# A change to a kernel

A Trainium2 kernel in Tile. Each change is traced through the code before it is run; then its result is given, and at the end why.

## The inputs

From the reference program:

~~~python
D_MODEL = 1024
BATCH = 1
SEQ = 256
DEPTH = 2
HEAD_DIM = 64
NSA_Q_HEADS = 6
NSA_KV_HEADS = 2
NSA_HPG = NSA_Q_HEADS // NSA_KV_HEADS
NSA_WIDTH = NSA_Q_HEADS * HEAD_DIM
N_BRANCH = 3
NSA_KV_COLS = N_BRANCH * 2 * NSA_KV_HEADS * HEAD_DIM
CMP_BLOCK = 32
CMP_STRIDE = 16
CMP_HIDDEN = 64
SEL_BLOCK = 64
SEL_TOP_N = 16
WINDOW = 512
FORCE_SCORE = 1.0e4
GLA_HEADS = 6
GLA_DK = 32
GLA_DV = 64
GLA_WIDTH = GLA_HEADS * GLA_DV
GLA_GATE_RANK = 16
GLA_GATE_NORM = 16.0
GLA_CHUNK = 64
POOL_WINDOWS = (2, 4, 8, 16)
POOL_GROUPS = 4
POOL_GROUP = 64
POOL_WIDTH = POOL_GROUPS * POOL_GROUP
MIX_WIDTH = NSA_WIDTH + GLA_WIDTH + POOL_WIDTH
SPLIT_SIZES = (NSA_WIDTH, NSA_KV_COLS, NSA_Q_HEADS * N_BRANCH,
               GLA_HEADS * GLA_DK, GLA_HEADS * GLA_DK, GLA_WIDTH, GLA_GATE_RANK, GLA_WIDTH,
               POOL_WIDTH)
P_IN = sum(SPLIT_SIZES)
D_FF = 4 * D_MODEL
ROPE_THETA = 500000.0
ROPE_DIM = HEAD_DIM // 4
Q_BLOCK = 128
SEL_Q_BLOCK = 32
LN_EPS = 1e-5
CONV_A = 4
def setup_inputs(seed=0):
    out = dict(first_inputs(seed))
    for name, value in second_inputs(seed + 1).items():
        if name != "x":
            out[name + "_2"] = value
    return out
def setup_inputs(seed=0):
    import zlib
    import numpy as np
    out = dict(_drawn_inputs(seed))
    spreads = {}
    factors = {'gla_b_gate': 8.0,
     'gla_norm_g': 8.0,
     'pool_scale': 8.0,
     'l0_lru_b_a_2': 39.829,
     'l0_lru_b_x_2': 8.0,
     'l0_ffn_conv_b_2': 5.399,
     'l1_ssm_conv_b_2': 7.753,
     'l1_ffn_conv_b_2': 8.0,
     'cmp_pos': 4.088}
    for name, (base, spread) in spreads.items():
        noise = np.random.default_rng([zlib.crc32(name.encode()), seed]).standard_normal(out[name].shape)
        drawn = base * np.exp(spread * noise) if base else spread * noise
        out[name] = __import__('jax').numpy.asarray(drawn.astype(out[name].dtype))
    for name, factor in factors.items():
        out[name] = (out[name] * factor).astype(out[name].dtype)
    return out
~~~

## The kernel

This version passes the check below. Parts that the changes do not touch are left out, as marked.

~~~python
from contextlib import ExitStack
import numpy as np
import concourse.bass as bass
import concourse.tile as tile
from concourse import mybir
F32 = mybir.dt.float32
F32R = mybir.dt.float32r
U32 = mybir.dt.uint32
AF = mybir.ActivationFunctionType
OP = mybir.AluOpType
AX = mybir.AxisListType
PSUM = bass.MemoryType.PSUM
L = 2
D = 1024
T1 = 256
NEG = -1.0e30
ALPHA = float(4.0 ** 0.25)
LN_EPS = 1e-5
WARM = 12
EPS = 1e-6
def _fm_chunks(w, per):
    k, m = w.shape
    n = m // (128 * per)
    a = w.reshape(k // 128, 128, n, per, 128)
    return np.ascontiguousarray(a.transpose(2, 1, 3, 0, 4)).reshape(n, 128, -1)
def _row_chunks(w, nk):
    k, m = w.shape
    a = w.reshape(k // (128 * nk), nk, 128, m)
    return np.ascontiguousarray(a.transpose(0, 2, 1, 3)).reshape(k // (128 * nk), 128, -1)
def _cols(v):
    return np.ascontiguousarray(np.asarray(v).reshape(-1, 128).T)
OFF = np.cumsum([0, 384, 768, 18, 192, 192, 384, 16, 384, 256])
# ... lines 33 to 46 left out
TM, FMC = _w_in_groups()
TMC = [len(g) for g in TM]
# ... lines 49 to 114 left out
def view(ap, off, dims):
    return bass.AP(tensor=ap.tensor, offset=ap.offset + off, ap=[list(ap.ap[0])] + [list(d) for d in dims])
def weights(a):
    def all_(name, piece=1024):
        for i in range(a[name].shape[0]):
            yield name, i, piece
# ... lines 121 to 149 left out
class Kern:
    def __init__(self, ctx, tc, a, vecs, nvec):
        self.ctx, self.tc, self.nc, self.a, self.vecs = ctx, tc, tc.nc, a, vecs
        E = ctx.enter_context
        self.const = E(tc.tile_pool(name="const", bufs=1))
        self.wraw = E(tc.tile_pool(name="wraw", bufs=3))
        self.whl = E(tc.tile_pool(name="whl", bufs=5))
        self.pp = E(tc.tile_pool(name="pp", bufs=1, space=PSUM))
        self.gi = 0
        self.nvec = nvec
        self.epst = {}
        self.order, self.raws = weights(a), []
    def tables(self, name, behind=None):
        with self.tc.issue_after(behind.ins) if behind else ExitStack():
            self.nc.scalar.preload_act_table_set(name)
    def eps(self, v):
        if v not in self.epst:
            t = self.const.tile([128, 1], F32, name=f"c{len(self.epst)}")
            self.nc.vector.memset(t, v)
            self.epst[v] = t
        return self.epst[v]
    def cload(self, name, pool=None, eng=None):
        ap = self.a[name]
        t = (pool or self.const).tile(list(ap.shape), F32, name=name)
        (eng or self.nc.sync).dma_start(t, ap)
        return t
    def v(self, name, k=0, p=128):
        o = self.vecs[name] + k
        return self.vec[0:p, o:o + 1]
    BANKS = {"mm": 2, "a": 2, "b": 1, "c": 1, "d": 2}
    GEMM = ("mm", "mm", "a", "a", "b", "c")
    def bank(self, tag="d"):
        return self.pp.tile([128, 512], F32, tag=tag, bufs=self.BANKS[tag], name=tag)
    def mbank(self):
        return self.bank("mm")
    def gbank(self):
        self.gi += 1
        return self.bank(self.GEMM[self.gi % len(self.GEMM)])
    def wchunk(self, ap, piece=1024):
        key, out = self.ready
        assert key == (ap.tensor.name, ap.offset, piece), (key, ap.tensor.name, ap.offset, piece)
        self.advance()
        return out
    def fetch(self):
        nxt = next(self.order, None)
        if nxt:
            name, i, piece = nxt
            ap = self.a[name][i]
            n = ap.shape[-1]
            raw = self.wraw.tile([128, 2048], F32, tag="raw", name="raw")
            self.dma = self.nc.sync.dma_start(raw[:, :n], ap)
            self.raws.append(((ap.tensor.name, ap.offset, piece), raw, n, piece))
    def advance(self):
# ... lines 203 to 207 left out
        for s in range(0, n, piece):
            h = self.whl.tile([128, 1024], F32R, tag="wh", name="wh")[:, :piece]
            l = self.whl.tile([128, 1024], F32R, tag="wl", name="wl")[:, :piece]
# ... lines 211 to 215 left out
    def warm(self, n, x, behind=None):
        with self.tc.issue_after(behind.ins) if behind else ExitStack():
            d = self.bank()
            for _ in range(n):
                self.nc.tensor.matmul(d[:, 0:128], lhsT=x, rhs=x, start=True, stop=True)
    def mm3(self, out, lh, ll, rh, rl, first, last, **kw):
        mm = self.nc.tensor.matmul
        mm(out, lhsT=lh, rhs=rh, start=first, stop=False, **kw)
        mm(out, lhsT=lh, rhs=rl, start=False, stop=False, **kw)
        self.pe = mm(out, lhsT=ll, rhs=rh, start=False, stop=last, **kw)
    def split(self, xh, xl, x):
        self.nc.scalar.activation(xh, x, AF.Copy)
        self.nc.vector.tensor_tensor(xl, x, xh, op=OP.subtract)
    def layernorm(self, pool, h, g, b, xh, xl, after=None, nd=7):
        nc = self.nc
        V, A = nc.vector, nc.scalar
        nt = lambda name: pool.tile([128, 272], F32, name=name, tag=name, bufs=1)[:, :256]
        z0 = nt("z0")
        csb = pool.tile([128, 272], F32R, name="c", tag="u", bufs=2)[:, :256]
        acc = pool.tile([128, 512], F32, name="acc2", tag="acc2", bufs=1)
        state = {}
        def first(k, y):
            if k == 0:
                V.scalar_tensor_tensor(z0, h[:, 0], ALPHA, y, op0=OP.mult, op1=OP.add)
                cp = self.bank()
                nc.tensor.matmul(cp[:, :256], lhsT=self.ones, rhs=z0, start=True, stop=True)
                A.activation(csb, cp[:, :256], AF.Copy, scale=1.0 / 128)
                V.tensor_tensor(h[:, 0], z0, csb, op=OP.subtract)
            else:
                V.scalar_tensor_tensor(h[:, k], h[:, k], ALPHA, y, op0=OP.mult, op1=OP.add)
        def shift(o):
            nc.tensor.matmul(o, lhsT=self.minus, rhs=csb, start=False, stop=True)
        def add(k, y):
            V.tensor_tensor(h[:, k], y, h[:, k], op=OP.add)
        def stats(k):
            sq = pool.tile([128, 272], F32, name="sq", tag="sq", bufs=3)[:, :256]
# ... lines 252 to 294 left out
    def first_block(self, h, after, late):
        with ExitStack() as c:
            E, tc = c.enter_context, self.tc
            self.c1 = E(tc.tile_pool(name="c1", bufs=1))
            xh, xl = (x[:, :, 0:256] for x in self.X)
            nc = self.nc
            z = self.c1.tile([128, 6, 128], F32, name="azero")
# ... lines 302 to 309 left out
            self.vec = self.c1.tile([128, self.nvec[0]], F32, name="vec1")
            nc.sync.dma_start(self.vec, self.a["vec1"])
            self.k1 = k
            def consts(*names):
                for n in names:
                    k[n] = self.cload(n, self.c1)
            self.minus = self.c1.tile([128, 128], F32R, name="minus")
            nc.scalar.activation(self.minus, self.ident, AF.Copy, scale=-1.0)
            self.consts = [lambda: consts("rope", "rst", "icnt"), lambda: consts("ones64", "nmask", "gmask"), late]
            self.S = self.c1.tile([64, 3, 3, 128], F32, name="S")
            nc.gpsimd.memset(self.S, 0.0)
            self.upad = self.c1.tile([128, 2, 272], F32, name="upad")
            nc.gpsimd.memset(self.upad, 0.0)
            for l in range(L):
                with ExitStack() as c2:
                    self.p1 = c2.enter_context(tc.tile_pool(name="p1", bufs=1))
                    self.w1 = c2.enter_context(tc.tile_pool(name="w1", bufs=2))
                    self.mix1(l, h, xh, xl)
                with ExitStack() as c2:
                    self.p1 = c2.enter_context(tc.tile_pool(name="p1f", bufs=1))
                    self.w1 = c2.enter_context(tc.tile_pool(name="w1f", bufs=2))
                    self.ffn1(l, h, xh, xl, after)
    def mix1(self, l, h, xh, xl):
# ... lines 333 to 335 left out
        V, A = nc.vector, nc.scalar
        sm = p1.tile([128, 64 + 64 + 256 + 192], F32, name="sml", tag="sml", bufs=1)
        (nc.scalar if l else nc.sync).dma_start(sm, a[f"sm{l}"])
        cw1 = p1.tile([128, 2, 16, 64], F32, name="cw1", tag="cw1", bufs=1)
# ... lines 340 to 342 left out
        def stage(i):
            if l == 0:
                with self.tc.issue_after(self.dma.ins):
                    self.consts[i]()
                    if i == 1:
                        cw(nc.sync)
        w2, pos, pw, wg2 = sm[:, 0:64], sm[:, 64:128], sm[:, 128:384], sm[0:16, 384:576]
        def tok(n, evac):
            C = TMC[n]
# ... lines 352 to 368 left out
        def fm(n, evac):
            (wh, wl), = self.wchunk(a[f"winf{l}"][n])
            ps = self.mbank()[:, :256]
            for k in range(8):
                s = slice(k * 128, k * 128 + 128)
                self.mm3(ps, wh[:, s], wl[:, s], xh[:, k], xl[:, k], k == 0, k == 7)
            evac(ps)
        def rope(x):
            tab = k1["rope"]
            ra = w1.tile([128, 2, 6, 16], F32, name="ra", tag="ra", bufs=1)
            rb = w1.tile([128, 2, 6, 16], F32, name="rb", tag="rb", bufs=1)
            cosb = view(tab, 0, [[32, 2], [0, 6], [1, 16]])
            sa = view(tab, 16, [[32, 2], [0, 6], [1, 8]])
            sb = view(tab, 24, [[32, 2], [0, 6], [1, 8]])
            V.tensor_tensor(ra, x[:, :, :, 0:16], cosb, op=OP.mult)
            V.tensor_tensor(rb[:, :, :, 0:8], x[:, :, :, 8:16], sa, op=OP.mult)
            V.tensor_tensor(rb[:, :, :, 8:16], x[:, :, :, 0:8], sb, op=OP.mult)
            V.tensor_tensor(x[:, :, :, 0:16], ra, rb, op=OP.add)
        def to_T(dst, src):
            for j in range(3):
                b = self.bank()
                for t in range(2):
                    tr(b[:, t * 128:t * 128 + 128], src[:, t, 2 * j:2 * j + 2].rearrange("p a b -> p (a b)"))
                A.activation(dst[:, j], b[:, :256], AF.Copy)
        mh = p1.tile([128, 8, 256], F32R, name="mh", tag="mh")
        ml = p1.tile([128, 8, 256], F32R, name="ml", tag="ml")
        qsb = p1.tile([128, 2, 6, 64], F32, name="qsb", tag="tb")
        gsb = p1.tile([128, 2, 34], F32, name="gsb", tag="gsb")
        qT = p1.tile([128, 3, 256], F32, name="qT", tag="qT")
        def ev_q(t, ps):
            A.activation(qsb[:, t].rearrange("p a b -> p (a b)"), ps[:, :384], AF.Copy)
            V.tensor_copy(gsb[:, t], ps[:, 384:418])
        tok(1, ev_q)
        stage(0)
        glT = p1.tile([16, 256], F32, name="glT", tag="glT")
# ... lines 404 to 407 left out
        gq = p1.tile([64, 3, 256], F32, name="gq", tag="gq")
        gk = p1.tile([64, 3, 256], F32, name="gk", tag="gk")
        for p in range(3):
            def ev(ps, p=p):
                A.activation(gq[:, p], ps[0:64], AF.Copy)
                A.activation(gk[:, p], ps[64:128], AF.Copy)
            fm(1 + p, ev)
        stage(1)
        G = self.gla_front(l, gq, gk, glT, wg2)
        rope(qsb)
        to_T(qT, qsb)
        sg = p1.tile([128, 2, 18], F32, name="sg", tag="sg")
# ... lines 420 to 422 left out
        pl = p1.tile([128, 2, 256], F32, name="pl", tag="pl")
        ic = k1["icnt"].rearrange("p (a b) -> p a b", a=2)
        for p in range(2):
            u = up[:, p]
            fm(7 + p, lambda ps, u=u: A.activation(u[:, 16:], ps, AF.Copy))
            s2, s4, s8 = (w1.tile([128, 512], F32, name="P", tag="P", bufs=3) for _ in range(3))
# ... lines 429 to 442 left out
            t = w1.tile([128, 256], F32, name="pm", tag="og")
# ... lines 444 to 446 left out
        ksb = p1.tile([128, 2, 6, 64], F32, name="ksb", tag="gos")
        tok(0, lambda t, ps: A.activation(ksb[:, t].rearrange("p a b -> p (a b)"), ps[:, :384], AF.Copy))
        rope(ksb)
        kT = p1.tile([128, 3, 256], F32, name="kT", tag="kT")
        to_T(kT, ksb)
        vcT = p1.tile([128, 256], F32, name="vcT", tag="vcT")
        fm(0, lambda ps: A.activation(vcT, ps, AF.Copy))
        tb = [p1.tile([128, 16, 2, 15], F32, name=f"tb{j}", tag=f"tb{j}") for j in range(2)]
# ... lines 455 to 466 left out
        hx = w1.tile([128, 30], F32, name="hx", tag="hx")
        hu = w1.tile([128, 30], F32, name="hu", tag="hu")
# ... lines 469 to 482 left out
        kc = p1.tile([128, 15], F32, name="kc", tag="kc")
        vc = p1.tile([15, 128], F32, name="vc", tag="vc")
        A.activation(kc, cb[:, 0:15], AF.Copy)
        A.activation(vc, vb[0:15, 0:128], AF.Copy)
        vsb = p1.tile([128, 2, 256], F32, name="vsb", tag="vsb")
        tok(2, lambda t, ps: A.activation(vsb[:, t], ps[:, :256], AF.Copy))
        gv = p1.tile([128, 2, 384], F32, name="gv", tag="tb")
        tok(3, lambda t, ps: A.activation(gv[:, t], ps[:, :384], AF.Copy))
        gos = p1.tile([128, 3, 256], F32, name="gos", tag="gos")
        self.gla_back(l, G, gv, gos)
        self.nsa(l, qT, kT, kc, vsb, vc, sg, mh, ml)
        big = p1.tile([128, 2048], F32, name="big", tag="cw1")
        gs = big[:, 0:768].rearrange("p (a t) -> p a t", a=3)
        for p in range(3):
            og = w1.tile([128, 256], F32, name="og", tag="og")
# ... lines 498 to 504 left out
        def last(m, o):
            add(m, o)
            stats(m)
# ... lines 508 to 524 left out
    def ffn1(self, l, h, xh, xl, after):
        nc, a, p1, w1 = self.nc, self.a, self.p1, self.w1
        V, A = nc.vector, nc.scalar
        hh = p1.tile([128, 32, 256], F32R, name="hh", tag="hh")
        hl = p1.tile([128, 32, 256], F32R, name="hl", tag="hl")
        def relu2(m, o):
            r = w1.tile([128, 256], F32, name="r", tag="r")
            v = w1.tile([128, 256], F32, name="v", tag="v")
            A.activation(r, o, AF.Relu)
            V.tensor_tensor(v, r, r, op=OP.mult)
            self.split(hh[:, m], hl[:, m], v)
# ... lines 536 to 562 left out
    def sigm_from_neg(self, out, nx):
        A = self.nc.scalar
        A.activation(out, nx, AF.Exp)
        A.activation(out, out, AF.Ln, bias=1.0)
        A.activation(out, out, AF.Exp, scale=-1.0)
    def nsa(self, l, qT, kT, kc, vsb, vc, sg, mh, ml):
# ... lines 569 to 572 left out
        for t in range(2):
            W = 128 * (t + 1)
            q = slice(t * 128, t * 128 + 128)
            P = w1.tile([128, 6, 15], F32, name="pc", tag="pc")
# ... lines 577 to 583 left out
            m = w1.tile([128, 6], F32, name="cm", tag="cm")
# ... lines 585 to 594 left out
            for g in range(2):
# ... lines 596 to 598 left out
                cT = w1.tile([15, 384], F32, name="cT", tag="cT", bufs=1)
# ... lines 600 to 602 left out
            for h in range(3):
                for g in range(2):
# ... lines 605 to 607 left out
                    P = w1.tile([128, 512], F32, name="P", tag="P", bufs=3)
                    m = w1.tile([128, 2], F32, name="m2", tag="m2", bufs=4)
                    sm = w1.tile([128, 2], F32, name="s2", tag="s2", bufs=4)
# ... lines 611 to 625 left out
                    PT = w1.tile([128, 512], F32, name="PT", tag="PT", bufs=2)
# ... lines 627 to 634 left out
    def gla_front(self, l, gq, gk, glT, wg2):
        nc, p1, w1, k1 = self.nc, self.p1, self.w1, self.k1
        mm, V, A = nc.tensor.matmul, nc.vector, nc.scalar
        x = p1.tile([64, 3, 256], F32, name="gx", tag="ta")
        y = p1.tile([64, 3, 256], F32, name="gy", tag="gy")
        e = p1.tile([64, 3, 256], F32, name="ge", tag="ge")
        kt = p1.tile([128, 2, 192], F32, name="gkt", tag="gkt")
        dc = p1.tile([64, 3, 4], F32, name="dc", tag="dc")
# ... lines 643 to 669 left out
    def gla_back(self, l, G, gv, gos):
# ... lines 671 to 673 left out
        S = self.S
# ... lines 675 to 689 left out
        for t in range(2):
# ... lines 691 to 712 left out
            sq = w1.tile([128, 3, 128], F32, name="gsq", tag="gsq", bufs=1)
# ... lines 714 to 722 left out
NF = 22
SLOPES = [float(2.0 ** (-8.0 * (i + 1) / 16)) for i in range(16)]
def prep2(i, add, vec):
# ... lines 726 to 772 left out
    vec("dtb", np.tile(g("l1_dt_bias"), 4)[:, None])
    vec("alog", np.tile(g("l1_a_log"), 4)[:, None])
# ... lines 775 to 799 left out
class Kern2(Kern):
    def run(self, out):
        nc, a, tc = self.nc, self.a, self.tc
        E = self.ctx.enter_context
        st = E(tc.tile_pool(name="st", bufs=1))
        self.nrm = E(tc.tile_pool(name="nrm", bufs=1))
        h = st.tile([128, 8, T2], F32, name="h")
        self.X = [st.tile([128, 8, T2], F32R, name=n) for n in ("xh", "xl")]
# ... lines 808 to 816 left out
        v2 = st.tile([128, self.nvec[1]], F32, name="vec2")
        def late():
            nc.sync.dma_start(h[:, :, 0:16], a["metaT"].rearrange("p (k t) -> p k t", k=8))
            nc.sync.dma_start(v2, a["vec2"])
        w = self.vecs["mix_pre_norm0"]
        after, done = self.prenorm(h, lambda k: v2[:, w + k:w + k + 1], 0)
        self.first_block(x, after, late)
        self.vec = v2
        self.yn = E(tc.tile_pool(name="p2", bufs=1)).tile([128, 8, T2], F32, name="yn")
        wv = lambda name: lambda k: self.v(name, k)
        for l in range(2):
# ... lines 828 to 830 left out
            with ExitStack() as c2:
                self.p1 = c2.enter_context(tc.tile_pool(name=f"mx{l}", bufs=1))
                self.w1 = c2.enter_context(tc.tile_pool(name=f"mw{l}", bufs=2))
# ... lines 834 to 839 left out
            with ExitStack() as c2:
                self.p1 = c2.enter_context(tc.tile_pool(name=f"ff{l}", bufs=1))
                self.w1 = c2.enter_context(tc.tile_pool(name=f"fw{l}", bufs=2))
# ... lines 843 to 848 left out
    def rms_rstd(self, sqs, n, N, warm=False):
        nc = self.nc
        st = self.bank()[:, :N]
        for i, s in enumerate(sqs):
            last = nc.tensor.matmul(st, lhsT=self.ones, rhs=s, start=i == 0, stop=i == len(sqs) - 1)
        if warm:
            self.warm(WARM, self.ones, last)
        rs = self.nrm.tile([128, T2], F32, name="rs", tag="rs", bufs=1)[:, :N]
        nc.scalar.activation(rs, st, AF.Ln, scale=1.0 / n, bias=self.eps(EPS))
        self.last = nc.scalar.activation(rs, rs, AF.Exp, scale=-0.5)
        return rs
    def sumsq(self, state, k, x, N):
        nc = self.nc
        sq = self.nrm.tile([128, T2], F32, name="sq", tag="sq", bufs=3)[:, :N]
        nc.scalar.activation(sq, x, AF.Square)
        if k == 0:
            state["a"] = sq
        elif k < 7:
            acc = state["a"] if k > 1 else self.nrm.tile([128, T2], F32, name="acc", tag="acc", bufs=1)[:, :N]
            nc.vector.tensor_tensor(acc, state["a"], sq, op=OP.add)
            state["a"] = acc
        else:
            state["s"] = [state["a"], sq]
    def prenorm(self, h, w, lo):
        nc = self.nc
        N = T2 - lo
        state = {}
        def after(k):
            x = h[:, k, lo:]
            nc.scalar.activation(self.X[0][:, k, lo:], x, AF.Copy, scale=w(k))
            nc.vector.scalar_tensor_tensor(self.X[1][:, k, lo:], x, w(k), self.X[0][:, k, lo:], op0=OP.mult, op1=OP.subtract)
            self.sumsq(state, k, x, N)
        return after, lambda: self.rms_rstd(state["s"], D, N)
    def normalized(self, h, w, rs, lo, z, ks=range(8)):
        N = T2 - lo
        for k in ks:
            u = self.nrm.tile([128, T2], F32, name="u", tag="u", bufs=2)[:, :N]
            self.nc.vector.scalar_tensor_tensor(u, h[:, k, lo:], self.v(w, k), rs, op0=OP.mult, op1=OP.mult)
            self.split(z[0][:, k, lo:], z[1][:, k, lo:], u)
    def scaled(self, o, rs):
        N = o.shape[-1]
        t = self.w1.tile([128, T2], F32, name="so", tag="so", bufs=2)[:, :N]
        self.nc.vector.tensor_tensor(t, o, rs, op=OP.mult)
        return t
    def postnorm(self, h, w, lo):
        nc = self.nc
        N = T2 - lo
        y = self.yn
        state = {}
        def feed(k, ps, first=True, last=True):
            if first:
                if last:
                    self.sumsq(state, k, ps, N)
                nc.scalar.activation(y[:, k, :N], ps, AF.Copy, scale=self.v(w, k) if last else 1.0)
            else:
                state["w"] = True
                nc.vector.tensor_tensor(y[:, k, :N], ps, y[:, k, :N], op=OP.add)
                self.sumsq(state, k, y[:, k, :N], N)
        def finish(after):
            rs = self.rms_rstd(state["s"], D, N, True)
            for k in range(8):
                if "w" in state:
                    nc.vector.scalar_tensor_tensor(y[:, k, :N], y[:, k, :N], self.v(w, k), rs, op0=OP.mult, op1=OP.mult)
                else:
                    nc.vector.tensor_tensor(y[:, k, :N], y[:, k, :N], rs, op=OP.mult)
                nc.vector.tensor_tensor(h[:, k, lo:], h[:, k, lo:], y[:, k, :N], op=OP.add)
                after(k)
        return feed, finish
    def gemm_k(self, chunks, M, x, banks):
        nk = 8 // chunks.shape[0]
        for k in range(8):
            if k % nk == 0:
                pcs = self.wchunk(chunks[k // nk], 1024 if M == 512 else M)
            per = pcs[0][0].shape[-1] // M
            wh, wl = pcs[(k % nk) // per]
            for m, ps in enumerate(banks):
                s = slice((k % per) * M + m * 128, (k % per) * M + m * 128 + 128)
                self.mm3(ps, wh[:, s], wl[:, s], x[0][:, k], x[1][:, k], k == 0, k == 7)
    def ffn2(self, l, h, rs, lo, lo2, feed):
        nc, a, p1, w1 = self.nc, self.a, self.p1, self.w1
        V, A = nc.vector, nc.scalar
        N, N2 = T2 - lo, T2 - lo2
        sh = N - N2
        X = [x[:, :, lo:] for x in self.X]
        z = [p1.tile([128, 8, T2], F32R, name=f"fz{i}") for i in range(2)]
        Z = [x[:, :, lo:] for x in z]
        self.tables("gelu_apprx_tanh_and_others", self.last)
        hh = p1.tile([128, NF, T2], F32R, name="hh2", tag="hh2")
        hl = p1.tile([128, NF, T2], F32R, name="hl2", tag="hl2")
        def conv(o, t):
            y = w1.tile([128, T2], F32, name="cv", tag="cv", bufs=4)[:, :N2]
            A.activation(y, o[:, sh:], AF.Identity, scale=self.v(f"fcw2{l}", t), bias=self.v(f"fcb{l}", t))
            for j in (1, 2):
                z = max(0, j - sh)
                if j == 1:
                    y1 = w1.tile([128, T2], F32, name="cv1", tag="cv1", bufs=2)[:, :N]
# ... lines 945 to 950 left out
        def gated(j, og, ou):
            g = conv(og, j)
            u = conv(ou, NF + j)
            self.last = A.activation(g, g, AF.Gelu_apprx_tanh)
            V.tensor_tensor(u, g, u, op=OP.mult)
            self.split(hh[:, j, :N2], hl[:, j, :N2], u)
# ... lines 957 to 960 left out
        NU = 13
# ... lines 962 to 975 left out
        for m in range(8):
            o = self.gbank()[:, :N2]
            A_ = [(p, list(range(i * 8, i * 8 + 8))) for i, p in enumerate(self.wchunk(a[f"fdna{l}"][m]))] if m % 2 == 0 else []
            if m % 2 == 0:
                bp = self.wchunk(a[f"fdnb{l}"][m // 2], 768)
            B_ = [(bp[m % 2], list(range(16, 22)))]
            if m % 2:
                A_ = [(p, list(range(i * 8, i * 8 + 8))) for i, p in enumerate(self.wchunk(a[f"fdna{l}"][m]))]
# ... lines 984 to 991 left out
    def gemm8(self, chunks, xh, xl, N, sink, bank=None):
        m = 0
        for c in range(chunks.shape[0]):
            for wh, wl in self.wchunk(chunks[c]):
                o = (bank or self.mbank)()[:, :N]
                for k in range(8):
                    s = slice(k * 128, k * 128 + 128)
                    self.mm3(o, wh[:, s], wl[:, s], xh[:, k], xl[:, k], k == 0, k == 7)
                sink(m, o)
                m += 1
    def conv4(self, y, o, pre, t):
        self.nc.scalar.activation(y, o, AF.Identity, scale=self.v(f"{pre}cw3", t), bias=self.v(f"{pre}cb", t))
        for j in (1, 2, 3):
            self.nc.vector.scalar_tensor_tensor(y[:, j:], o[:, :T2 - j], self.v(f"{pre}cw{3 - j}", t), y[:, j:],
                                                op0=OP.mult, op1=OP.add)
    def softplus(self, x, tmp):
        nc = self.nc
        V, A = nc.vector, nc.scalar
        e, w, ln = (tmp[:, i] for i in range(3))
        A.activation(e, x, AF.Abs)
        A.activation(e, e, AF.Exp, scale=-1.0)
        V.tensor_scalar(w, e, 1.0, None, op0=OP.add)
        last = A.activation(ln, w, AF.Ln)
        V.scalar_tensor_tensor(w, w, -1.0, e, op0=OP.add, op1=OP.subtract)
        V.tensor_tensor(ln, ln, w, op=OP.subtract)
        V.scalar_tensor_tensor(x, x, 0.0, ln, op0=OP.max, op1=OP.add)
        return last
    def griffin(self, h, rs, feed):
        nc, a, p1, w1 = self.nc, self.a, self.p1, self.w1
        V, A, mm = nc.vector, nc.scalar, nc.tensor.matmul
        X = self.X
        Z = [p1.tile([128, 8, T2], F32R, name=f"az{i}") for i in range(2)]
# ... lines 1024 to 1026 left out
        gt = p1.tile([128, 8, T2], F32, name="lgt")
        xc = p1.tile([128, 8, T2], F32, name="lxc", tag="lxc")
        tr = p1.tile([128, 8, T2], F32, name="ltr", tag="ltr")
        tt = p1.tile([128, 8, T2], F32, name="ltt")
# ... lines 1031 to 1038 left out
        sp = p1.tile([128, 8], F32, name="lsp")
        o = self.vecs["lam"]
        V.tensor_scalar(sp, self.vec[:, o:o + 8], -1.0, None, op0=OP.mult)
        last = self.softplus(sp, p1.tile([128, 4, 8], F32, name="lst"))
        V.tensor_scalar(sp, sp, -4.0, None, op0=OP.mult)
        hb_ = p1.tile([128, 16], F32, name="lhb")
        o = self.vecs["lba"]
        V.tensor_scalar(hb_, self.vec[:, o:o + 16], 0.5, None, op0=OP.mult)
        ns = p1.tile([128, 18], F32, name="lns")
# ... lines 1048 to 1053 left out
        def lru_gates(k):
            ti = w1.tile([128, T2], F32, name="lti", tag="ll1", bufs=3)
            for j, dst in ((0, tr[:, k]), (1, ti)):
                g = self.bank()[:, :T2]
                w = lw[:, (k * 2 + j) * 128:(k * 2 + j) * 128 + 128]
                mm(g, lhsT=w, rhs=xc[:, k], start=True, stop=True)
                A.activation(dst, g, AF.Tanh, scale=0.5, bias=hb_[:, j * 8 + k:j * 8 + k + 1])
            V.scalar_tensor_tensor(xc[:, k], ti, 1.0, xc[:, k], op0=OP.add, op1=OP.mult)
            return A.activation(tt[:, k], tr[:, k], AF.Tanh, scale=sp[:, k:k + 1], bias=sp[:, k:k + 1])
        def lru(k):
            l1 = w1.tile([128, T2], F32, name="ll1", tag="ll1", bufs=3)
            A.activation(l1, tt[:, k], AF.Ln, scale=-1.0, bias=1.0)
            A.activation(tt[:, k], tt[:, k], AF.Ln, scale=-0.5, bias=self.eps(1e-37))
            V.tensor_tensor(l1, tt[:, k], l1, op=OP.subtract)
            A.activation(l1, l1, AF.Exp, scale=0.5)
            V.tensor_tensor(l1, l1, xc[:, k], op=OP.mult)
            A.activation(tr[:, k], tr[:, k], AF.Exp, scale=sp[:, k:k + 1], bias=sp[:, k:k + 1])
            V.tensor_tensor_scan(l1, tr[:, k], l1, 0.0, op0=OP.mult, op1=OP.add)
            V.tensor_tensor(l1, l1, gt[:, k], op=OP.mult)
            self.split(X[0][:, k], X[1][:, k], l1)
        def ev_x(m, o):
            self.conv4(xc[:, m], o, "l", m)
            self.last = lru_gates(m)
        self.gemm8(a["ain"][2:6], *Z, T2, ev_x, self.gbank)
        kT = p1.tile([128, T2], F32, name="akT")
        vT = p1.tile([128, T2], F32, name="avT")
        qT = p1.tile([128, 8, T2], F32, name="aqT")
        vA = p1.tile([128, 2, 128], F32, name="avA")
        vM = p1.tile([16, 128], F32, name="avM")
        def ev_qkv(m, o):
            if m == 0:
                A.activation(kT[:, 0:128], o[:, 144:272], AF.Copy)
                A.activation(kT[:, 128:256], o[:, 16:144], AF.Copy)
                A.activation(kT[:, 256:272], o[:, 0:16], AF.Copy)
            elif m == 1:
                A.activation(vT, o, AF.Copy)
                b = self.bank()
                for j in range(2):
                    nc.tensor.transpose(b[:, j * 128:j * 128 + 128], vT[:, 16 + 128 * j:144 + 128 * j], self.ident)
                nc.tensor.transpose(b[0:16, 256:384], vT[:, 0:16], self.ident)
                A.activation(vA.rearrange("p a b -> p (a b)"), b[:, 0:256], AF.Copy)
                A.activation(vM, b[0:16, 256:384], AF.Copy)
            else:
                A.activation(qT[:, m - 2], o, AF.Copy, scale=slope[:, 18 + m - 2:19 + m - 2])
        for c in range(5):
            self.gemm8(a["ain"][6 + c:7 + c], *Z, T2, lambda m, o: ev_qkv(2 * c + m, o), self.gbank if c < 3 else None)
            with self.tc.issue_after(self.last.ins):
                if c == 1:
                    self.tables("natural_log_exp_and_others")
                for k in range(2 * c - 2, 2 * c) if c else ():
                    lru(k)
        yb = [p1.tile([128, 8, T2], F32R, name=f"yb{i}", tag=t) for i, t in enumerate(("lxc", "ltr"))]
        qM = p1.tile([128, 8, 16], F32, name="aqM")
        V.tensor_copy(qM, qT[:, :, 0:16])
        def softmax(P, m, hs, nsk, scales):
            n = P.shape[1]
            V.tensor_tensor(m[:, 0, :n], m[:, 0, :n], hs, op=OP.mult)
            V.tensor_tensor(m[:, 0, :n], m[:, 0, :n], nsk, op=OP.min)
            V.tensor_tensor(m[:, 1, :n], m[:, 0, :n], nsk, op=OP.subtract)
            A.activation(m[:, 1, :n], m[:, 1, :n], AF.Exp)
            for i in range(n):
                A.activation(P[:, i], P[:, i], AF.Exp, scale=scales[i], bias=m[:, 0, i:i + 1],
                             accum_out=m[:, 2, i:i + 1])
            V.tensor_tensor(m[:, 2, :n], m[:, 2, :n], m[:, 1, :n], op=OP.add)
            V.reciprocal(m[:, 2, :n], m[:, 2, :n])
        def scores(P, sc, b, m):
            V.tensor_tensor_reduce(P, sc, b, scale=-0.125, scalar=3.0e38, op0=OP.add, op1=OP.min, accum_out=m)
        def attend(blk, kv, hb):
            W = 272 if blk else 144
            k0 = 0 if blk else 128
            q0 = 16 + 128 * blk
            bt = bias[:, 144:416] if blk else bias[:, 0:144]
            kp = slice(kv * 64, kv * 64 + 64)
            P = w1.tile([128, 4, T2], F32, name="aP", tag="aP")[:, :, :W]
            m = w1.tile([128, 3, 4], F32, name="am", tag="am")
            h0 = kv * 8 + hb * 4
            for i in range(4):
                sc = self.bank("a")
                mm(sc[:, :W], lhsT=qT[kp, hb * 4 + i, q0:q0 + 128], rhs=kT[kp, k0:272], start=True, stop=True)
                scores(P[:, i], sc[:, :W], bt, m[:, 0, i:i + 1])
            softmax(P, m, slope[:, h0:h0 + 4], ns[:, h0:h0 + 4], [-s for s in SLOPES[h0:h0 + 4]])
            nb = 2 if blk else 1
            for i in range(4):
                V.tensor_scalar(P[:, i], P[:, i], m[:, 2, i:i + 1], None, op0=OP.mult)
            PT = w1.tile([128, 4, 2, 128], F32, name="aPT", tag="aPT", bufs=1)
            PM = w1.tile([16, 512], F32, name="aPM", tag="aPM")
            pm = self.bank()
            for i in range(4):
                nc.tensor.transpose(pm[0:16, i * 128:i * 128 + 128], P[:, i, 128 * nb:128 * nb + 16], self.ident)
            A.activation(PM, pm[0:16], AF.Copy)
            per = 2 if blk else 4
            for i0 in range(0, 4, per):
                pt = self.bank("b")
                for i in range(per):
                    for j in range(nb):
                        c = (i * nb + j) * 128
                        nc.tensor.transpose(pt[:, c:c + 128], P[:, i0 + i, j * 128:j * 128 + 128], self.ident)
                A.activation(PT[:, i0:i0 + per, 0:nb],
                             pt.rearrange("p (a b c) -> p a b c", a=per, b=nb), AF.Copy)
            o = self.bank("c")
            mm(o[kp], lhsT=vM[:, kp], rhs=PM, start=True, stop=False, skip_group_check=True)
            for i in range(4):
                for j in range(nb):
                    vv = vA[:, (1 - j) if blk else 0, kp]
                    mm(o[kp, i * 128:i * 128 + 128], lhsT=vv, rhs=PT[:, i, j], start=False, stop=j == nb - 1,
                       skip_group_check=True)
            ov = o[kp].rearrange("p (a t) -> p a t", a=4)
            s = slice(hb * 4, hb * 4 + 4)
            self.split(yb[0][kp, s, q0:q0 + 128], yb[1][kp, s, q0:q0 + 128], ov)
        def attend_meta(kv):
            kp = slice(kv * 64, kv * 64 + 64)
            sc = self.bank("a")
            mm(sc[:, 0:16], lhsT=qM[kp].rearrange("p a b -> p (a b)"), rhs=kT[kp, 256:272], start=True, stop=True)
            P = w1.tile([128, 1, 16], F32, name="aPq", tag="aPq")
            m = w1.tile([128, 3, 4], F32, name="am", tag="am")
            scores(P[:, 0], sc[:, 0:16], bias[:, 416:432], m[:, 0, 0:1])
            softmax(P, m, slope[:, 16 + kv:17 + kv], ns[:, 16 + kv:17 + kv], [slope[:, 26 + kv:27 + kv]])
            V.tensor_scalar(P[:, 0], P[:, 0], m[:, 2, 0:1], None, op0=OP.mult)
            pt = self.bank("b")
            nc.tensor.transpose(pt[0:16, 0:128], P[:, 0], self.ident)
            PM = w1.tile([16, 512], F32, name="aPM", tag="aPM")
            A.activation(PM[:, 0:128], pt[0:16, 0:128], AF.Copy)
            o = self.bank("c")
            mm(o[kp, 0:128], lhsT=vM[:, kp], rhs=PM[:, 0:128], start=True, stop=True)
            ov = o[kp, 0:128].rearrange("p (a t) -> p a t", a=8)
            self.split(yb[0][kp, :, 0:16], yb[1][kp, :, 0:16], ov)
        with self.tc.issue_after(self.last.ins):
            for hb in range(2):
                for blk in (1, 0):
                    for kv in range(2):
                        attend(blk, kv, hb)
            for kv in range(2):
                attend_meta(kv)
        self.gemm8(a["aouta"], *X, T2, lambda m, o: feed(m, o, True, False))
        self.gemm8(a["aoutb"], *yb, T2, lambda m, o: feed(m, o, False, True))
    def mamba(self, h, rs, feed):
        nc, a, p1, w1 = self.nc, self.a, self.p1, self.w1
        V, A, mm, tr = nc.vector, nc.scalar, nc.tensor.matmul, nc.tensor.transpose
        X = self.X
        Z = [p1.tile([128, 8, T2], F32R, name=f"sz{i}") for i in range(2)]
        lo = 14
        cut = lambda z: [x[:, :, lo:] for x in z]
        dram = self.ctx.enter_context(self.tc.tile_pool(name="scr", bufs=1, space=bass.MemoryType.DRAM))
        tri = self.cload("stri", p1)
        rst = self.cload("srst", p1)
        mh = [X, Z]
        g0 = [self.bank(t)[:, :T2] for t in ("b", "a", "a", "c", "mm")]
        self.gemm_k(a["bina"], 640, X, g0)
        na = p1.tile([128, 1], F32, name="sna")
        A.activation(na, self.v("alog"), AF.Exp)
        V.tensor_scalar(na, na, -1.0, None, op0=OP.mult)
        dt = p1.tile([128, T2], F32, name="sdt")
        V.tensor_tensor(dt, g0[0], rs, op=OP.mult)
        A.activation(dt, dt, AF.Identity, bias=self.v("dtb"))
        self.last = self.softplus(dt, w1.tile([128, 4, T2], F32, name="sst_", tag="scsb"))
        da = p1.tile([128, T2], F32, name="sda")
        cs = p1.tile([128, T2], F32, name="scs")
        V.tensor_scalar(da, dt, na, None, op0=OP.mult)
        V.tensor_tensor_scan(cs, rst, da, 0.0, op0=OP.mult, op1=OP.add)
        csd = dram.tile([32, T2], F32, name="csd")
        nc.sync.dma_start(csd, cs[0:32])
        lc = p1.tile([32, 2], F32, name="slc")
        V.tensor_copy(lc, view(cs[0:32], 15, [[128, 2]]))
        lcd = dram.tile([32, 2], F32, name="lcd")
        nc.sync.dma_start(lcd, lc)
        V.tensor_copy(cs[32:64], dt[32:64])
        cT = p1.tile([128, 2, 64], F32, name="scT")
        c0 = p1.tile([16, 64], F32, name="sc0")
        b = self.bank("b")
        for c in range(2):
            tr(b[:, c * 64:c * 64 + 64], cs[0:64, 16 + 128 * c:144 + 128 * c], self.ident[0:64, 0:64])
        tr(b[0:16, 128:192], cs[0:64, 0:16], self.ident[0:64, 0:64])
        A.activation(cT.rearrange("p a b -> p (a b)"), b[:, 0:128], AF.Copy)
        A.activation(c0, b[0:16, 128:192], AF.Copy)
        bc = lambda h, n, p, inner: bass.AP(tensor=csd.tensor, offset=csd.offset + h * T2, ap=[[0, p]] + inner)
        last = p1.tile([128, 32, 2], F32, name="slast")
        nc.sync.dma_start(last.rearrange("p a b -> p (a b)"), bass.AP(tensor=lcd.tensor, offset=lcd.offset, ap=[[0, 128], [1, 64]]))
        w0 = p1.tile([16, 32], F32, name="sw0")
        wc = p1.tile([128, 32], F32, name="swc")
        dec = p1.tile([128, 32], F32, name="sdec")
        V.tensor_tensor(w0, last[0:16, :, 0], c0[:, 0:32], op=OP.subtract)
        V.tensor_tensor(wc, last[:, :, 1], cT[:, 0, 0:32], op=OP.subtract)
        def conv_silu(dst, o, t):
            y = w1.tile([128, T2], F32, name="scv", tag="scv", bufs=3)
            self.conv4(y, o, "s", t)
            silu(dst, y)
        def silu(dst, x):
            with self.tc.issue_after(self.last.ins):
                self.silus.append(A.activation(dst, x, AF.Silu))
        ssqs = [p1.tile([128, 4, T2], F32, name=f"sssq{i}") for i in range(2)]
        yall = [self.yn, p1.tile([128, 8, T2], F32, name="syb")]
        def mdbank():
            self.gi += 1
            return self.bank("mm" if self.gi % 2 else "d")
        def ends():
            A.activation(w0, w0, AF.Exp)
            A.activation(wc, wc, AF.Exp)
            A.activation(dec, last[:, :, 1], AF.Exp)
            V.tensor_tensor(w0, w0, c0[:, 32:64], op=OP.mult)
            V.tensor_tensor(wc, wc, cT[:, 0, 32:64], op=OP.mult)
        def decays(g):
            csb = w1.tile([128, 4, T2], F32, name="scsb", tag="scsb")
            nc.sync.dma_start(csb, bc(4 * g, 4, 128, [[1, 4 * T2]]))
            e2 = w1.tile([128, 2, T2], F32, name="se2", tag="se2")
            for e in range(2):
                nc.sync.dma_start(e2[e * 64:e * 64 + 64], bc(4 * g + e, 2, 64, [[2 * T2, 2], [1, T2]]))
            with self.tc.issue_after(self.last.ins if g == 1 else self.silus[-1].ins):
                if g != 1:
                    self.tables("natural_log_exp_and_others")
                if g == 5:
                    rstd(0)
                if g == 0:
                    ends()
                A.activation(e2, e2, AF.Exp)
                W = w1.tile([128, 2, 4, 128], F32, name="sW", tag="sW")
                W0 = w1.tile([16, 4, 16], F32, name="sW0", tag="sW0")
                for c in range(2):
                    for i in range(4):
                        A.activation(W[:, c, i], csb[:, i, 16 + 128 * c:144 + 128 * c], AF.Relu, scale=-1.0,
                                     bias=cT[:, c, 4 * g + i:4 * g + i + 1])
                V.tensor_tensor(W0, csb[0:16, :, 0:16], view(c0, 4 * g, [[1, 4], [0, 16]]), op=OP.subtract)
                V.tensor_scalar(W0, W0, 0.0, None, op0=OP.min)
                A.activation(W, W, AF.Exp, scale=-1.0)
                self.last = A.activation(W0, W0, AF.Exp)
            if g:
                self.tables("silu_and_others", self.last)
            self.decay.append((W, W0, e2))
        NORM = range(4, 12)
        def group(g):
            u = X if g < 2 else Z
            yb = yall[g // 4][:, (g % 4) * 2:(g % 4) * 2 + 2]
            B = w1.tile([128, T2], F32, name="sB", tag="sB")
            C = w1.tile([128, T2], F32, name="sC", tag="sC")
            x = w1.tile([128, 2, T2], F32, name="sx", tag="sx")
            zz = w1.tile([128, 2, T2], F32, name="szz", tag="szz")
            def sink(m, o):
                if g < 2:
                    o = self.scaled(o, rs[:, T2 - o.shape[-1]:])
                if m == 0:
                    conv_silu(B, o, 16 + g)
                elif m == 1:
                    conv_silu(C, o, 24 + g)
                elif m < 4:
                    conv_silu(x[:, m - 2], o, 2 * g + m - 2)
                else:
                    silu(zz[:, m - 4, lo:], o)
                if g * 6 + m in NORM:
                    self.normalized(h, "mix_pre_norm1", rs, 0, Z, (NORM.index(g * 6 + m),))
                step(6 * g + m)
            if g > 1:
                decays(g)
            if g:
                self.gemm8(a["bin"][3 * g - 2:3 * g], *u, T2, sink, mdbank)
                self.gemm8(a["bin"][3 * g:3 * g + 1], *cut(u), T2 - lo, lambda m, o: sink(4 + m, o), mdbank)
            else:
                for m in range(4):
                    sink(m, g0[m + 1])
                self.gemm8(a["bin"][0:1], *cut(u), T2 - lo, lambda m, o: sink(4 + m, o), mdbank)
                decays(0)
                decays(1)
            stages = ssd(g, B, C, x, zz, yb, *self.decay.pop(0))
            for n in STEPS:
                slots.setdefault(6 * g + 6 + n, []).append(stages)
        STEPS = (0, 1, 3, 4, 5)
        slots = {}
        def step(n):
            with self.tc.issue_after(self.pe.ins):
                for stages in slots.get(n, ()):
                    next(stages, None)
        def ssd(g, B, C, x, zz, yb, W, W0, e2):
            cb = self.bank("b")
            for c in range(2):
                s = slice(16 + 128 * c, 144 + 128 * c)
                mm(cb[:, c * 128:c * 128 + 128], lhsT=B[:, s], rhs=C[:, s], start=True, stop=True)
            mm(cb[0:16, 256:272], lhsT=B[:, 0:16], rhs=C[:, 0:16], start=True, stop=True)
            cm = w1.tile([128, 272], F32, name="scm", tag="scm", bufs=1)
            V.tensor_tensor(cm[:, 0:256].rearrange("p (c l) -> p c l", c=2), cb[:, 0:256].rearrange("p (c l) -> p c l", c=2),
                            view(tri, 0, [[0, 2], [1, 128]]), op=OP.mult)
            V.tensor_tensor(cm[0:16, 256:272], cb[0:16, 256:272], tri[0:16, 0:16], op=OP.mult)
            V.tensor_tensor(W, W, view(cm, 0, [[128, 2], [0, 4], [1, 128]]), op=OP.mult)
            V.tensor_tensor(W0, W0, view(cm[0:16], 256, [[0, 4], [1, 16]]), op=OP.mult)
            yield
            xt = self.bank("a")
            for c in range(2):
                for j in range(2):
                    tr(xt[:, c * 256 + j * 128:c * 256 + j * 128 + 128], x[:, j, 16 + 128 * c:144 + 128 * c], self.ident)
            xd = w1.tile([128, 2, 4, 64], F32, name="sxd", tag="sxd")
            xw = w1.tile([128, 4, 64], F32, name="sxw", tag="sxw")
            x4 = xt.rearrange("p (c h d) -> p c h d", c=2, h=4)
            V.tensor_tensor(xd, x4, view(cT, 32 + 4 * g, [[64, 2], [1, 4], [0, 64]]), op=OP.mult)
            V.tensor_tensor(xw, x4[:, 0], view(wc, 4 * g, [[1, 4], [0, 64]]), op=OP.mult)
            xt0 = self.bank("a")
            for j in range(2):
                tr(xt0[0:16, j * 128:j * 128 + 128], x[:, j, 0:16], self.ident)
            tr(xt0[0:16, 256:384], B[:, 0:16], self.ident)
            tr(xt0[:, 384:512], B[:, 16:144], self.ident)
            xd0 = w1.tile([16, 4, 64], F32, name="sxd0", tag="sxd0", bufs=1)
            xw0 = w1.tile([16, 4, 64], F32, name="sxw0", tag="sxw0", bufs=1)
            x04 = xt0[0:16, 0:256].rearrange("p (h d) -> p h d", h=4)
            V.tensor_tensor(xd0, x04, view(c0, 32 + 4 * g, [[1, 4], [0, 64]]), op=OP.mult)
            V.tensor_tensor(xw0, x04, view(w0, 4 * g, [[1, 4], [0, 64]]), op=OP.mult)
            bt = w1.tile([128, 256], F32, name="sbt", tag="sbt", bufs=1)
            A.activation(bt[0:16, 0:128], xt0[0:16, 256:384], AF.Copy)
            A.activation(bt[:, 128:256], xt0[:, 384:512], AF.Copy)
            yield
            st = self.bank("c")
            pv = w1.tile([128, 2, 4, 64], F32, name="spv", tag="spv")
            mm(st[:, 0:256], lhsT=bt[0:16, 0:128], rhs=xw0.rearrange("p h d -> p (h d)"), start=True, stop=True)
            mm(st[:, 256:512], lhsT=bt[:, 128:256], rhs=xw.rearrange("p h d -> p (h d)"), start=True, stop=True)
            s4 = st.rearrange("p (c h d) -> p c h d", c=2, h=4)
            A.activation(pv[:, 0], s4[:, 0], AF.Copy)
            V.tensor_tensor(pv[:, 1], pv[:, 0], view(dec, 4 * g, [[1, 4], [0, 64]]), op=OP.mult)
            V.tensor_tensor(pv[:, 1], pv[:, 1], s4[:, 1], op=OP.add)
            yield
            yo = self.bank("a")
            for q in range(2):
                for c in range(2):
                    mm(yo[:, q * 256 + c * 128:q * 256 + c * 128 + 128],
                       lhsT=pv[:, c, 2 * q:2 * q + 2].rearrange("p h d -> p (h d)"),
                       rhs=C[:, 16 + 128 * c:144 + 128 * c], start=True, stop=True)
            yd = self.bank("a")
            for q in range(2):
                for c in range(2):
                    for e in range(2):
                        mm(yd[e * 64:e * 64 + 64, q * 256 + c * 128:q * 256 + c * 128 + 128],
                           lhsT=xd[:, c, 2 * q + e], rhs=W[:, c, 2 * q + e], start=True, stop=True)
            y0 = self.bank("c")
            for q in range(2):
                for e in range(2):
                    mm(y0[e * 64:e * 64 + 64, q * 16:q * 16 + 16], lhsT=xd0[:, 2 * q + e], rhs=W0[:, 2 * q + e],
                       start=True, stop=True)
            A.activation(yb[:, :, 0:16], y0[:, 0:32].rearrange("p (q l) -> p q l", q=2), AF.Copy)
            v2 = lambda t: t.rearrange("p (q l) -> p q l", q=2)
            V.tensor_tensor(yb[:, :, 16:], v2(yo), e2[:, :, 16:], op=OP.mult)
            V.tensor_tensor(yb[:, :, 16:], yb[:, :, 16:], v2(yd), op=OP.add)
            for j in range(2):
                V.scalar_tensor_tensor(yb[:, j, lo:], x[:, j, lo:], self.v("dsk", 2 * g + j), yb[:, j, lo:],
                                       op0=OP.mult, op1=OP.add)
            V.tensor_tensor(yb[:, :, lo:], yb[:, :, lo:], zz[:, :, lo:], op=OP.mult)
            sq = [self.nrm.tile([128, T2], F32, name="sq", tag="sq", bufs=3) for _ in range(2)]
            for j in range(2):
                A.activation(sq[j][:, lo:], yb[:, j, lo:], AF.Square)
            yield
            ss = self.bank("b")[:, lo:T2]
            for j in range(2):
                mm(ss, lhsT=self.ones, rhs=sq[j][:, lo:], start=j == 0, stop=j == 1)
            A.activation(ssqs[g // 4][:, g % 4, lo:], ss, AF.Copy)
        def rstd(half):
            ssq = ssqs[half][:, :, lo:]
            A.activation(ssq, ssq, AF.Ln, scale=1.0 / 256, bias=self.eps(EPS))
            A.activation(ssq, ssq, AF.Exp, scale=-0.5)
        def normed(half, k):
            y = yall[half][:, k, lo:]
            V.scalar_tensor_tensor(y, y, self.v("gnorm", half * 8 + k), ssqs[half][:, k // 2, lo:], op0=OP.mult, op1=OP.mult)
            self.split(*(x[:, k, lo:] for x in mh[half]), y)
        def outa(m, o):
            feed(m, o, True, False)
            step(48 + m)
            if m == STEPS[-1]:
                self.tables("natural_log_exp_and_others", self.silus[-1])
                rstd(1)
                for k in range(8):
                    normed(1, k)
        self.silus, self.decay = [], []
        self.tables("silu_and_others", self.last)
        for g in range(8):
            group(g)
            if g > 4:
                for k in ((0, 1), (2, 3, 4), (5, 6, 7))[g - 5]:
                    normed(0, k)
        self.gemm8(a["bouta"], *cut(mh[0]), T2 - lo, outa)
        self.gemm8(a["boutb"], *cut(mh[1]), T2 - lo, lambda m, o: feed(m, o, False, True))
def _pack(i):
    arrays, vecs, nvec = {}, {}, []
    def add(name, v):
        arrays[name] = np.ascontiguousarray(v, dtype=np.float32)
    for prep, consts, name in ((prep1, consts1, "vec1"), (prep2, consts2, "vec2")):
        parts, n = [], [0]
        def vec(name, v):
            vecs[name] = n[0]
            parts.append(np.asarray(v))
            n[0] += v.shape[1]
        prep(i, add, vec)
        consts(add)
        add(name, np.concatenate(parts, 1))
        nvec.append(n[0])
    return arrays, vecs, nvec
def body(ctx, tc, a, vecs, nvec, out):
    nc = tc.nc
    Kern2(ctx, tc, a, vecs, nvec).run(out)
def kernel(**inputs):
    import concourse.bacc as bacc
    from concourse.bass_utils import run_bass_kernel_spmd
    inputs = {k: np.asarray(v) for k, v in inputs.items()}
    arrays, vecs, nvec = _pack(inputs)
    nc = bacc.Bacc("TRN2", target_bir_lowering=False, num_devices=1)
    a = {k: nc.dram_tensor(k, v.shape, F32, kind="ExternalInput").ap() for k, v in arrays.items()}
    out = nc.dram_tensor("out", (8, 128, T1), F32, kind="ExternalOutput").ap()
    with tile.TileContext(nc) as tc, ExitStack() as ctx:
        body(ctx, tc, a, vecs, nvec, out)
    r = run_bass_kernel_spmd(nc, [arrays], core_ids=[0])
    o = r.results[0]["out"]
    return np.ascontiguousarray(o.transpose(2, 0, 1)).reshape(1, T1, D)
~~~

## The check

Each version is built for the chip and then run in the instruction-level simulator with its race detector on. The run must end, and the outputs must be finite and agree with the reference within bounds. A version can fail by a data race, a semaphore race, a deadlock, NaN or inf, wrong values, a read of memory that it has not written, or a refusal by the build. The simulator fills memory that was never written with NaN and refuses most reads of bytes that still belong to an earlier tile. Tile gives a tile its slot at its first write; tiles of one tag take their slots in the order in which the code first writes them, while other ready work may be reordered; a deadlock over slots is found when the kernel is built.

## Change 1, to the kernel above

~~~diff
--- before.py
+++ after.py
@@ -1314,7 +1314,7 @@
             stages = ssd(g, B, C, x, zz, yb, *self.decay.pop(0))
             for n in STEPS:
                 slots.setdefault(6 * g + 6 + n, []).append(stages)
-        STEPS = (0, 1, 3, 4, 5)
+        STEPS = (0, 1, 3, 5, 7)
         slots = {}
         def step(n):
             with self.tc.issue_after(self.pe.ins):
~~~

### Trace

1. The diff has one hunk. `STEPS` goes from `(0, 1, 3, 4, 5)` to `(0, 1, 3, 5, 7)`. It moves the fourth and fifth resumptions of each `ssd` generator. It touches the PSUM tags `a`, `b`, `c`; the SBUF tags `sW`, `sW0`, `se2`, `sC`, `sx`, `szz`, `sxd`, `sxd0`, `spv` and `sq`; the tiles `ssqs`; and the trigger `m == STEPS[-1]` in `outa`.

2. Are there still as many resumptions as stages? `ssd` has four `yield`s, so five parts: cb/cm; transposes; states; y and squares; then `ss` with the copy to `ssqs`. Five entries in `STEPS` match. Part 4 now runs at step 6g+11 (was 6g+10) and part 5 at 6g+13 (was 6g+11).

3. Does each slot get registered before it is reached? Group 0 registers 6, 7, 9, 11, 13 at its end, before step 6. Group 1 registers 12, 13, 15, 17, 19 before step 12. Slot 13 thus holds [group 0, group 1]: group 0 takes part 5, then group 1 takes part 2. Each generator keeps its own position through its `yield`s; the list order only sets which is coded first.

4. Do the double-buffered tiles survive the later part 4? `w1` has `bufs=2`. For g=0, `W`, `W0`, `e2`, `C`, `x`, `zz` are last used at step 11, the last sink call of group 1. `decays(2)` and group 2's sinks from m=1 on allocate the third instances after that. For the middle g=3, the last use is at step 29 and `decays(5)` follows it. `sxd` is written at 6g+7, read at 6g+11, and next written at 6g+13. `sxd0`, with one buffer, has the same gap. `spv` goes from 6g+9 to 6g+11, with the next at 6g+15. None of these waits needs a later release ahead of it in code order.

5. Could `sq` (`bufs=3`) deadlock across the wider gap between parts 4 and 5? Two tiles are written at 6g+11 and read at 6g+13; the next pair comes at 6g+17. `normalized` uses tag `u`, not `sq`. For g=7 the gap is steps 53 to 55, inside `outa`, where `feed(m, o, True, False)` skips `sumsq`. This closes.

6. PSUM: at step 13, part 5 of group 0 takes bank `b` and copies it out; part 2 of group 1 takes two `a` banks and evacuates them. Bank `b` was last taken by group 1's part 1 at step 12, whose readers are the `cm` instructions already written. No bank holder waits on a later piece of code.

7. Does the tail complete? For g=7 the steps are 48, 49, 51, 53, 55. `outa` calls `step(48 + m)` for m = 0..7, so 55 is reached at m=7. `if m == STEPS[-1]` is tested after that `step`, so at m=7 `rstd(1)` and the eight `normed(1, k)` follow part 5 of group 7. `boutb` is issued afterwards. Group 6 finishes at step 49. Half 1 is complete in time.

8. Is half 0 complete when `rstd(0)` reads it? `decays` has `if g == 5: rstd(0)`, and `group(5)` calls `decays(g)` under `if g > 1` before its `gemm8`, hence before step 30. Part 5 writes `ssqs[g // 4][:, g % 4, lo:]`: g=0 at step 13, g=1 at 19, g=2 at 25, g=3 at 18+13 = 31. Steps 30 to 35 belong to group 5, so step 31 is its m=1. Before the change, g=3 wrote at step 29, in group 4.

9. What does `rstd(0)` then read? `ssq = ssqs[half][:, :, lo:]` covers all four planes. `A.activation(ssq, ssq, AF.Ln, ...)` reads plane 3, columns 14 up to `T2`. Is there another writer? `ssqs` is created by `p1.tile([128, 4, T2], F32, ...)` with no memset; its only writers are part 5's copy and `rstd` itself. `issue_after` only adds ordering and cannot bring forward an instruction coded later. Tile derives dependencies from accesses in traced order, so the later write becomes write-after-read behind this `Ln`. Plane 3 therefore has no producer on any schedule.

10. What follows if the run went on? Part 5 of group 3 would write the raw sum of squares over plane 3 at step 31, and no second `rstd(0)` turns it into a reciprocal root. `normed(0, 6)` and `normed(0, 7)`, after group 7, would multiply by the raw sum. Values would be wrong as well, but later than the read.

11. Weighing: slots, banks and the tail hold, so a build deadlock is not indicated. The certain and earliest fault is the `Ln` in `rstd(0)` reading `ssqs[0][:, 3, 14:]` before any write: bytes never written or left by an earlier tile. NaN is the same event under another report, and wrong values come behind it. The forecast is a refused read of unwritten memory.

Verdict before the run: it reads memory that it has not written, or goes out of bounds (chance of passing: 2 in 100).

### Result

The version read memory that it had not written, or went out of bounds.

~~~text
RuntimeError: Attempt to read data for sbuf tensor sssq0_12807 (id: 1513) accessed memory that's potentially conflicting with
  - hh2_10060 (line 936, 
~~~

## Trying a fix

Step 9 found it: sssq0_12807 (id 1513) is `ssqs[0]`, and hh2_10060, line 936, is the earlier `ffn2` tile in those bytes; the message is cut there. `rstd(0)` must follow step 31, so it moves to `decays(6)`, and `normed(0, k)` must follow it.

~~~diff
--- before.py
+++ after.py
@@ -1261,5 +1261,5 @@
                 if g != 1:
                     self.tables("natural_log_exp_and_others")
-                if g == 5:
+                if g == 6:
                     rstd(0)
                 if g == 0:
@@ -1419,6 +1419,6 @@
         for g in range(8):
             group(g)
-            if g > 4:
-                for k in ((0, 1), (2, 3, 4), (5, 6, 7))[g - 5]:
+            if g > 5:
+                for k in ((0, 1, 2, 3), (4, 5, 6, 7))[g - 6]:
                     normed(0, k)
         self.gemm8(a["bouta"], *cut(mh[0]), T2 - lo, outa)
~~~

`decays(6)` is coded after step 35, so all four planes of `ssqs[0]` are written, the last at step 31. The eight `normed(0, k)` now follow groups 6 and 7, still before `bouta` reads `X` and overwrites `yn`. No tile or bank is added, and `Ln` stays inside the logarithm table window. The remaining risk is a slot conflict from the wider `STEPS`, which the first fault could have hidden. Chance of passing: 90 in 100.

The patched version passed the check.

The run confirms the patch, though it was not run on a chip: `rstd(0)` in `decays(6)` meets four written planes, and no slot conflict appeared. The fault is cured with the new `STEPS` kept. Given up is the start of normalizing half 0 after group 5. Neither hunk was run alone. The first fault could not have hidden a slot deadlock from the wider `STEPS`, because such a deadlock is found when the kernel is built and the failing version had already reached the simulator; only later faults of the simulated run could have been hidden. Another place is the last entry of `STEPS`: 5 would restore step 29, at the price of that part of the change.

## Why change 1 failed

The rule: a statistic read over a whole tile has to be coded after the producer of every plane, since Tile orders accesses as traced and an in-place `Ln` cannot stand in for a missing first write. Before the change plane 3 was written at step 29, inside group 4, which put it ahead of the literal `if g == 5`. No other line protected it.

A chip would be harmed (not run): the `Ln` and `Exp` work on stale bytes, step 31 overwrites plane 3 with the raw sum, and `normed(0, 6)` and `normed(0, 7)` multiply by it.

The trace in hindsight. The forecast came by the right cause. Step 8 decided it, by setting 18+13 = 31 against `decays(5)` before step 30, and step 9 closed it by finding no other writer of plane 3; both hold. The result settles step 11's doubt in favour of bytes from an earlier tile. That the build reached simulation agrees with steps 4 to 6, and the patched version, which keeps the new `STEPS`, bears out steps 4 to 7 through to the end of the run. The wrong values of step 10 were not reached by the failing run; in the patched version plane 3 is still written at step 31, but `rstd(0)` comes after it. No deciding step rested on left-out lines.

To carry over. When a change delays stages of a software pipeline built from generators, compute the step of the last producer of every plane and compare it with each consumer fixed elsewhere, such as `if g == 5: rstd(0)`. A consumer tied to `STEPS[-1]` moves along; one tied to a literal group does not.
